# A change to a kernel

A Trainium2 kernel in raw Bass. Each change is traced through the code before it is run; then its result is given, and at the end why.

## The inputs

From the reference program:

~~~python
D_MODEL = 1024
BATCH = 1
SEQ = 256
DEPTH = 1
D_MIX = D_MODEL
N_MIXERS = 4
GROUP_W = D_MIX // N_MIXERS
HEAD_DIM = 64
N_HEADS_GROUP = GROUP_W // HEAD_DIM
QK_SCALE = HEAD_DIM ** -0.5
POOL_WINDOWS = (2, 4, 8, 16)
POOL_CH = GROUP_W // len(POOL_WINDOWS)
MAX_WINDOW = 16
RWKV_DECAY_LORA = 64
RWKV_A_LORA = 64
RWKV_GATE_LORA = 128
RWKV_COLS = 3 * GROUP_W + RWKV_DECAY_LORA + RWKV_A_LORA + RWKV_GATE_LORA
RWKV_GN_EPS = 64e-5
GLA_GATE_LORA = 16
GLA_GATE_TAU = 16.0
GLA_COLS = 4 * GROUP_W + GLA_GATE_LORA
CHUNK = 64
D_IN = GROUP_W + 4 * GROUP_W + RWKV_COLS + GLA_COLS
D_FF = 2816
NORM_EPS = 1e-6
GATE_FLOOR = 1e-30
DEPTH_2 = 2
N_A = DEPTH_2 // 2
N_B = DEPTH_2 - N_A
LRU_WIDTH = D_MODEL
LRU_BLOCKS = 4
LRU_BW = LRU_WIDTH // LRU_BLOCKS
CONV_W = 4
LRU_C = 8.0
N_HEADS = 16
D_ATTN = N_HEADS * HEAD_DIM
Q_BLOCK = 128
EPS = 1e-6
_drawn_inputs = setup_inputs
def setup_inputs(seed=0):
    out = dict(first_inputs(seed))
    for name, value in second_inputs(seed + 1).items():
        if name != "x":
            out[name + "_2"] = value
    return out
def setup_inputs(seed=0):
    import zlib
    import numpy as np
    out = dict(_drawn_inputs(seed))
    spreads = {}
    factors = {'pool_b': 8.0,
     'rwkv_k_k': 4.322,
     'rwkv_ln_b': 8.0,
     'ffn1_norm_2': 8.0,
     'mix_norm_2': 4.854,
     'a_b_r_2': 8.0,
     'a_b_i_2': 8.0,
     'kv_norm_2': 14.572,
     'k_norm_2': 25.503,
     'q_norm_2': 24.534,
     'ffn2_norm_2': 8.0,
     'a_conv_b_2': 2.989}
    for name, (base, spread) in spreads.items():
        noise = np.random.default_rng([zlib.crc32(name.encode()), seed]).standard_normal(out[name].shape)
        drawn = base * np.exp(spread * noise) if base else spread * noise
        out[name] = __import__('jax').numpy.asarray(drawn.astype(out[name].dtype))
    for name, factor in factors.items():
        out[name] = (out[name] * factor).astype(out[name].dtype)
    return out
~~~

## The kernel

This version passes the check below. Parts that the changes do not touch are left out, as marked.

~~~python
import concourse.bass as bass
from concourse import mybir
from contextlib import ExitStack
import math
F32 = mybir.dt.float32
F32R = mybir.dt.float32r
U32 = mybir.dt.uint32
ALU = mybir.AluOpType
ACT = mybir.ActivationFunctionType
P = 128
SEQ = 256
D = 1024
KD = D // P
TB = SEQ // P
G = 256
FF = 2816
NFC = FF // P
HD = 64
QK_SCALE = HD ** -0.5
NORM_EPS = 1e-6
# ... lines 21 to 23 left out
CHUNK = 64
NCH = SEQ // CHUNK
LRU_C = 8.0
MASKED_OUT = -1e30
RING = 6
VERSIONS = 10
BLK = 1024
# ... lines 31 to 36 left out
HALF = D // 2
NEAR = HALF // P
PAIR = 2 * P
# ... lines 40 to 45 left out
GROUPS = [(0, 1, 2, 3), (4, 5, 6, 7), (8, 9, 10, 11), (12, 13, 14, 15), (16, 17, 18, 19), (20, 21)]
# ... lines 47 to 61 left out
RAW_ROWS = {"lru_out": 4, "attn_out": 2}
def plan_blocks():
    first, stored, kinds, at = {}, {}, [], 0
    def add(phase, names, in_hbm=None):
        nonlocal at
        first[phase], stored[phase] = len(kinds), at
        kinds.extend(names)
        at += in_hbm or len(names)
# ... lines 70 to 73 left out
    add("ffn_c", ffn_kinds(), 3 * NFC)
    add("lru_in", ["split_in"] * 8)
# ... lines 76 to 84 stand in the diff
FIRST, STORED, KINDS, NBLK = plan_blocks()
DVE_SPLITS = (0, 1, 2, 3, 5)
BEHIND_ROWS = {"ffn_b": "mix_out", "ffn_d": "lru_out", "ffn_f": "attn_out"}
# ... lines 88 to 92 left out
Y_BEFORE = {"mix_out": 0, "lru_out": Y_SPLIT[0], "attn_out": Y_SPLIT[0] + Y_SPLIT[1]}
# ... lines 94 to 107 left out
    at, out = 0, {}
# ... lines 109 to 112 left out
CONST_AT, NCONST = const_offsets()
FIRST_CONSTS = sum(CONST_AT["all_ones"])
def tile_bank(i, spare):
    if i < 4:
        return 4 + i
# ... lines 118 to 124 stand in the diff
    return i
def lru_branch_block(i):
    return FIRST["lru_mid"] + LRU_ORDER.index(4 + i)
MIX_IN_ORDER = (25, 26, 21, 22, 19, 20, 23, 24) + tuple(range(9)) + (17, 18) + tuple(range(9, 17))
MIX_BANKS = (6, 7, 0, 1, 6, 7, 0, 1) + (6, 7) * 10
def mix_taken_before(p):
    earlier = [i for i in range(p) if MIX_BANKS[i] == MIX_BANKS[p]]
# ... lines 132 to 137 stand in the diff
    return n % RING
def nth(n):
    return n // RING + 1
def is_split(n):
    return KINDS[n] not in ("in", "lru", "rows")
def columns_of(n):
    return HALF if KINDS[n] in ("near", "far_short") else BLK
SPLITS_SO_FAR = [sum(is_split(m) for m in range(n % RING, n + 1, RING)) for n in range(NRING)]
def nth_split(n):
    return SPLITS_SO_FAR[n]
# ... lines 148 to 155 left out
class Chain:
    def __init__(self, engine, sem):
        self.engine, self.sem, self.count = engine, sem, 0
    def __call__(self, ins):
        ins.then_inc(self.sem, 1)
        self.count += 1
        self.engine.wait_ge(self.sem, self.count)
def build(nc, x_in, blocks, consts, out):
    ctx = ExitStack()
    with ctx:
        def sb(name, shape, dt=F32):
            return ctx.enter_context(nc.sbuf_tensor(name, shape, dt))
        def sem(name):
            return ctx.enter_context(nc.semaphore(name))
        raw = sb("raw", [P, RING, BLK])
        splits_at = nc.sbuf_base
        w_hi = sb("w_hi", [P, RING, BLK], F32R)
        w_lo = sb("w_lo", [P, RING, BLK], F32R)
        x = sb("x", [P, KD, SEQ])
        xn_at = nc.sbuf_base
        xn = sb("xn", [P, KD, 2, SEQ], F32R)
# ... lines 177 to 179 left out
        kv_in = nc.alloc_sbuf_tensor_at("kv_in", [P, KD, 2, SEQ], F32R, offset=kv_at)
# ... lines 181 to 184 left out
        cst = sb("cst", [P, NCONST])
        rstd = sb("rstd", [P, SEQ])
        rms = sb("rms", [P, SEQ])
        rstd_col = sb("rstd_col", [P, TB])
# ... lines 189 to 193 left out
        ps = ctx.enter_context(nc.psum_tensor("ps", [P, 8, 512], F32))
        HID = NFC * 2 * SEQ
        gate_up = arena[:, HID:HID + 2 * SEQ].rearrange("p (a b) -> p a b", a=2)
        gs = arena[:, HID + 2 * SEQ:HID + 3 * SEQ]
        squares_sum = arena[:, HID + 3 * SEQ:HID + 5 * SEQ]
# ... lines 199 to 203 left out
        def const(name, i=None, width=1):
            at, w = CONST_AT[name]
            if i is None:
                return cst[:, at:at + w]
            return cst[:, at + i * width:at + (i + 1) * width]
        arrived = [sem(f"arrived{s}") for s in range(RING)]
        hi_ready = [sem(f"hi_ready{s}") for s in range(RING)]
        lo_ready = [sem(f"lo_ready{s}") for s in range(RING)]
        used = [sem(f"used{s}") for s in range(RING)]
# ... lines 213 to 222 left out
        sum_ready = sem("sum_ready")
        total_ready = sem("total_ready")
        rms_ready = sem("rms_ready")
        first_rstd_ready = sem("first_rstd_ready")
        scaled_ready = sem("scaled_ready")
        rstd_ready = sem("rstd_ready")
        xn_hi_ready = sem("xn_hi_ready")
        xn_lo_ready = sem("xn_lo_ready")
# ... lines 231 to 237 left out
        dve_chain = sem("dve_chain")
# ... lines 239 to 251 left out
        def carve(at, *shape, of=None):
            size = 1
            for d in shape:
                size *= d
            piece = (arena if of is None else of)[:, at:at + size]
            if len(shape) == 2:
                return piece.rearrange("p (a b) -> p a b", a=shape[0])
            if len(shape) == 3:
                return piece.rearrange("p (a b c) -> p a b c", a=shape[0], b=shape[1])
            return piece
        def over(ap, n):
            return ap.unsqueeze(1).broadcast_to([ap.shape[0], n, ap.shape[1]])
        def flat(ap):
            return ap.rearrange("p a b -> p (a b)")
        def pair(b, n=8):
            return ps[:, b:b + 2, :].rearrange("p b (m s) -> p (b m) s", m=n // 2)
        def bank(b, n=2):
            return ps[:, b, :].rearrange("p (m s) -> p m s", m=n)
# ... lines 270 to 307 left out
        l_t, inv, inv_t, lak_t = (carve(2048 + 512 * i, 8, CHUNK, of=in_xn) for i in range(4))
# ... lines 309 to 311 left out
        state = [None] + [carve(4104 + 128 * i, 2, HD, of=in_splits) for i in range(3)]
# ... lines 313 to 315 left out
        ev = {name: sem(name) for name in (
            "proj_out gla_z gla_abs gla_ln gla_min gla_decay vt_done vt_out gla_qk sc_done sc_out o_done o_sq "
            "on_done on_root y_ready y_made y_hi y_lo lb_exp fn_done pool_ready pool_done folds "
            "qk_made qk_done qk_out far_out "
            "rw_mixed rw_lora_in rw_lora rw_iclr rw_rate rw_scan rw_cum rw_inv rw_g rw_kk_sq rw_kk_n rw_kk_max rw_kk_rn "
            "rw_dec rw_v rw_bonus_in rw_bonus rw_bonus_out rw_tok rw_tok_out rw_mat rw_mat_out rw_y rw_ym rw_z rw_z_out "
            "rw_lv rw_lv_out rw_wt rw_wt_out rw_ut rw_ut_out rw_u rw_u_out rw_st rw_st_out rw_o rw_o_out rw_mean rw_dev "
            "rw_var rw_gn_root").split()}
        def need(engine, name, value):
            engine.wait_ge(ev[name], value)
# ... lines 326 to 330 left out
        lru_a = carve(8216, KD, SEQ)
        lru_i = carve(10264, KD, SEQ)
# ... lines 333 to 341 stand in the diff
        stick = [carve(4096 + 768 * i, 6, P) for i in range(2)]
        pass_on = [carve(5632 + 774 * i, 6, P + 1) for i in range(2)]
        left = carve(7180, 6, P + 1)
        row_end = carve(11026, 6, P + 1)
        weights = [carve(7954 + 768 * i, 6, P) for i in range(2)]
# ... lines 347 to 356 stand in the diff
            sp.dma_start(cst[:, 0:FIRST_CONSTS], consts[:, 0:FIRST_CONSTS]).then_inc(gains_loaded, 16)
            sp.dma_start(raw[:, 0, :], blocks[0, :, :]).then_inc(arrived[0], 16)
            for a in range(4):
                sp.dma_start(x[:, 2 * a:2 * a + 2, :], x_in[:, 2 * a:2 * a + 2, :]).then_inc(x_loaded[a], 16)
            sp.dma_start(raw[:, 1, 0:HALF], blocks[1, :, 0:HALF]).then_inc(half_loaded, 16)
            sp.dma_start(raw[:, 1, HALF:], blocks[1, :, HALF:]).then_inc(arrived[1], 16)
            for n in range(2, RING):
                sp.dma_start(raw[:, n, :], blocks[n, :, :]).then_inc(arrived[n], 16)
            sp.dma_start(cst[:, FIRST_CONSTS:], consts[:, FIRST_CONSTS:]).then_inc(const_loaded, 16)
            def load(n, phase):
                before = n - RING
                if is_split(before):
                    sp.wait_ge(lo_ready[slot(n)], nth_split(before))
                else:
                    sp.wait_ge(used[slot(n)], nth(before))
                at, h0 = n - FIRST[phase], STORED[phase]
# ... lines 373 to 378 left out
                if KINDS[n] == "near":
                    c = NFC - 1 if at == NEAR_LAST else (at - 2 * LEAD) // 3 if at < near_block(FFN_STEPS) else at - near_block(FFN_STEPS) + FFN_STEPS
                    sp.dma_start(raw[:, slot(n), 0:HALF], blocks[h0 + stored_down(c), :, 0:HALF])\
                        .then_inc(arrived[slot(n)], 16)
                elif KINDS[n].startswith("far"):
                    i = 0 if at < NEAR_LAST else at - NEAR_LAST
                    group = GROUPS[i % len(GROUPS)]
                    start, stop = h0 + stored_down(group[0]), h0 + stored_down(group[-1]) + 1
                    cols = slice(HALF + PAIR * (i // len(GROUPS)), HALF + PAIR * (i // len(GROUPS) + 1))
# ... lines 388 to 393 stand in the diff
            for phase in ORDER:
                for n in range(max(FIRST[phase], RING), LAST[phase]):
                    load(n, phase)
            for a in range(4):
                sp.wait_ge(x_ready, 4 * (VERSIONS - 1) + a + 1)
                sp.dma_start(out[:, 2 * a:2 * a + 2, :], x[:, 2 * a:2 * a + 2, :]).then_inc(stored, 16)
            sp.wait_ge(stored, 16 * 4)
        @block.gpsimd
        def _(pool):
            def lo(n):
                pool.wait_ge(hi_ready[slot(n)], nth_split(n))
# ... lines 405 to 408 left out
                ins.then_inc(lo_ready[slot(n)], 1)
            def low_pieces(n, first):
# ... lines 411 to 414 left out
                ins.then_inc(lo_ready[slot(n)], 1)
            chain = Chain(pool, pool_chain)
            def mixer_tables():
                pool.wait_ge(const_loaded, 16)
                pool.wait_ge(rstd_ready, 2)
# ... lines 420 to 480 left out
        def _(act):
            chain = Chain(act, act_chain)
            state = {"next": 0, "norms": 0, "taken": 0}
            end = NRING
            def hi(n):
# ... lines 486 to 488 left out
                cols = slice(0, columns_of(n))
                nc.scalar.activation(w_hi[:, slot(n), cols], raw[:, slot(n), cols], ACT.Copy)\
                    .then_inc(hi_ready[slot(n)], 1)
            def hi_until(n):
                while state["next"] <= min(n, end - 1):
                    if is_split(state["next"]):
                        hi(state["next"])
                    state["next"] += 1
            def preload(func):
                chain(nc.scalar.activation(table[:, 0:4], table[:, 4:8], func))
            def norm(version, gains, then=ACT.Silu, after=None, behind=None):
                for a in range(4):
# ... lines 501 to 514 left out
                    nc.scalar.activation(squares(a, gains), pair_of_x(a), ACT.Square).then_inc(sq_ready, 1)
                    if version == 0:
                        hi_until(a + 1)
                preload(ACT.Sqrt)
# ... lines 519 to 524 stand in the diff
                if gains == "both":
                    act.wait_ge(scaled_ready, 1)
                    nc.scalar.activation(rms[:, :], scaled, ACT.Sqrt, scale=1.0 / D, bias=eps_squared[:, :]).then_inc(rms_ready, 1)
# ... lines 528 to 530 left out
                else:
                    nc.scalar.activation(rms[:, :], ps[:, 3, 0:SEQ], ACT.Sqrt, scale=1.0 / D, bias=const("norm_eps"))\
                        .then_inc(rms_ready, 1)
                if then:
                    preload(then)
            def norm_behind_rows(version, phase, gains):
                n0 = FIRST[phase]
                def square(a):
                    nc.scalar.activation(squares(a, gains), pair_of_x(a), ACT.Square).then_inc(sq_ready, 1)
# ... lines 540 to 549 left out
                act.wait_ge(total_ready, state["norms"])
                nc.scalar.activation(rms[:, :], ps[:, 3, 0:SEQ], ACT.Sqrt, scale=1.0 / D, bias=const("norm_eps"))\
                    .then_inc(rms_ready, 1)
# ... lines 553 to 675 left out
            def lru():
# ... lines 677 to 705 left out
                def gelu(half):
                    need(act, "lru_z", half + 1)
                    fours = slice(4 * half, 4 * half + 4)
                    nc.scalar.activation(gelu_z[:, fours, :], gelu_z[:, fours, :], ACT.Sigmoid,
                                         scale=2 * math.sqrt(2 / math.pi)).then_inc(ev["lru_gelu"], 1)
# ... lines 711 to 742 left out
                for i in range(RAW_ROWS["lru_out"], KD):
                    if i == KD - 1:
                        hi_until(FIRST["ffn_d"])
                    y_high("lru_out", lru_gate, i, "y_ready")
                hi_until(FIRST["ffn_d"] + 4)
# ... lines 748 to 792 stand in the diff
                    need(act, "at_z", c + 1)
                    z = ps[:, 2 * (c % 2):2 * (c % 2) + 2, 0:3 * P].rearrange("p b (m s) -> p b m s", m=3)
                    if c >= 2:
                        need(act, "at_w", c - 1)
                    for out_ap, scale in ((stick[c % 2][:, :, :], QK_SCALE), (pass_on[c % 2][:, :, 0:P], -QK_SCALE)):
                        ins = nc.scalar.activation(out_ap.rearrange("p (b m) s -> p b m s", b=2), z, ACT.Sigmoid, scale=scale)
                    ins.then_inc(ev["at_sig"], 1)
# ... lines 800 to 820 stand in the diff
                    y_high("attn_out", y, i, "at_y")
                hi_until(out_rows + 5)
                output(KD - 1)
# ... lines 824 to 831 left out
            steps = [
# ... lines 833 to 849 left out
        def _(v):
            chain = Chain(v, dve_chain)
            x_tiles, xn_tiles, sums_done, norms, roots = [0], [0], [0], [0], [0]
            def lo(n):
                v.wait_ge(hi_ready[slot(n)], nth_split(n))
                cols = slice(0, columns_of(n))
# ... lines 856 to 859 left out
            def low_halves(gains, a):
                for k in (2 * a, 2 * a + 1):
                    xn_tiles[0] += 1
                    v.wait_ge(xn_hi_ready, xn_tiles[0])
                    halves = halves_of(gains)
# ... lines 865 to 885 left out
                def add(a):
                    if a < 3:
                        v.wait_ge(acc_done, 3 * sums_done[0] + a + 1)
                    else:
                        v.wait_ge(used[slot(LAST[rows] - 1)], nth(LAST[rows] - 1))
                    nc.vector.scalar_tensor_tensor(pair_of_x(a), ps[:, a, :], scale, pair_of_x(a), ALU.mult, ALU.add)\
                        .then_inc(x_ready, 1)
                    x_tiles[0] += 1
                    v.wait_ge(x_ready, x_tiles[0])
# ... lines 895 to 932 left out
                def reciprocal(out_ap):
                    roots[0] += 1
                    v.wait_ge(rms_ready, roots[0])
                    return nc.vector.reciprocal(out_ap, rms[:, :])
# ... lines 937 to 974 left out
            def end_ffn(n0, scale, gains):
# ... lines 976 to 978 left out
                def add(a):
                    last = n0 + (near_block(NFC - 1), near_block(NFC - 1), far_block(5), far_block(11))[a]
                    b = (0, 2, 4, 0)[a]
                    v.wait_ge(used[slot(last)], nth(last))
                    of_x = x[:, 2 * a:2 * a + 2, :]
                    chain(nc.vector.scalar_tensor_tensor(of_x, ps[:, b:b + 2, 0:SEQ], scale, of_x, ALU.mult, ALU.add))
                    nc.vector.scalar_tensor_tensor(of_x, ps[:, b:b + 2, SEQ:], scale, of_x, ALU.mult, ALU.add)\
                        .then_inc(x_ready, 1)
                    x_tiles[0] += 1
                    v.wait_ge(x_ready, x_tiles[0])
# ... lines 989 to 1001 left out
                far_lo(10)
                add(2)
# ... lines 1004 to 1011 stand in the diff
                    chain(nc.vector.reciprocal(first_rstd, first_rstd))
                    return
# ... lines 1014 to 1019 left out
            def signal(ins, name):
                ins.then_inc(ev[name], 1)
                sent[name] = sent.get(name, 0) + 1
                v.wait_ge(ev[name], sent[name])
            sent = {}
            tt = nc.vector.tensor_tensor
            stt = nc.vector.scalar_tensor_tensor
            tsc = nc.vector.tensor_scalar
            def take(n, b, dst, scale=None):
                v.wait_ge(used[slot(n)], nth(n))
                src = ps[0:dst.shape[0], b, 0:SEQ]
                by = rstd[0:dst.shape[0], :]
                if scale is None:
                    ins = tt(dst, src, by, ALU.mult)
                else:
                    ins = stt(dst, src, scale, by, ALU.mult, ALU.mult)
                signal(ins, "proj_out")
# ... lines 1037 to 1316 left out
            def lru():
# ... lines 1318 to 1336 left out
                halves = [slice(0, 4), slice(4, 8)]
# ... lines 1338 to 1387 left out
                    if i > 4:
                        y_low("lru_out", lru_gate, i - 1)
# ... lines 1390 to 1419 stand in the diff
                    chain(nc.vector.memset(buf[:, :, P:], 0.0))
                    for j in range(2):
# ... lines 1422 to 1426 left out
                nc.vector.tensor_copy(mask_ident, const("ident"))
                for m in range(2):
# ... lines 1429 to 1467 stand in the diff
                    y_low("attn_out", y, i)
                lo(FIRST["attn_out"] + 5)
# ... lines 1470 to 1484 left out
            steps = [
# ... lines 1486 to 1500 left out
        def _(pe):
# ... lines 1502 to 1513 left out
            def feature_tiles(tiles, after_norm=None, between=None, in_halves=False):
                for k in range(KD):
                    if after_norm is not None:
                        pe.wait_ge(xn_lo_ready, KD * SPLIT_NORMS.index(after_norm) + k + 1)
                    for n, b in tiles:
# ... lines 1519 to 1522 left out
                        wh, wl = (w[:, slot(n), k * P:k * P + P] for w in (w_hi, w_lo))
# ... lines 1524 to 1563 left out
                        ins = nc.tensor.matmul(ps[:, 3, at:at + SEQ], const("all_ones"), of[:, half * SEQ:half * SEQ + SEQ],
                                               start=half == 0 and at == 0, stop=half == halves - 1 and of is parts[-1][0])
# ... lines 1566 to 1687 left out
                        ins = nc.tensor.transpose(bank(b)[:, t, c * P:c * P + P], src[:, c, t * P:t * P + P], const("ident"))
# ... lines 1689 to 1713 left out
            def projections(n0, norm, total, spare):
                before = taken[0]
                taken[0] += total
                together = 2 if norm == "g_lru" else 4
                todo = iter(range(together, total))
                def products(tiles, **when):
                    if norm in DIRECT_GAINS:
                        direct_tiles(tiles, **when)
                    else:
                        head_tiles(tiles, kv_in if norm == "g_kv" else xn, **when)
                products([(n0 + i, ps[:, 4 + i, 0:SEQ]) for i in range(together)], after_norm=norm,
                         between=(3, total_squares) if together == 4 else (KD - 2, lambda: total_squares(2)))
                def tile(count=1):
                    for _ in range(count):
                        i = next(todo)
                        if tile_before(i, spare):
                            need(pe, "proj_out", before + tile_before(i, spare))
                        if tile_bank(i, spare) == 3:
                            pe.wait_ge(rstd_ready, norms[0])
                        products([(n0 + i, ps[:, tile_bank(i, spare), 0:SEQ])])
                return tile
# ... lines 1735 to 1742 left out
            def mixer_one():
                n0 = FIRST["mix_in"]
                order = iter(range(2, 27))
                def tile(count=1):
                    for _ in range(count):
                        p = next(order)
                        if mix_taken_before(p):
                            need(pe, "proj_out", mix_taken_before(p))
                        direct_tiles([(n0 + p, ps[:, MIX_BANKS[p], 0:SEQ])])
# ... lines 1752 to 1930 left out
                for closes, lhs, rhs in ((False, u, mrb_t), (True, v_tok, mrk_t)):
                    for t in range(TB):
                        for c in range(2):
                            for e in range(2):
                                for j in range(2):
                                    own, cols = slice(CHUNK * e, CHUNK * e + CHUNK), slice(c * P + HD * j, c * P + HD * j + HD)
# ... lines 1937 to 1956 left out
            def lru():
                before = taken[0]
                projections(FIRST["lru_in"], "g_lru", KD, LRU_SPARE)(KD - 2)
                def gates(b):
                    n = lru_gates_block(b)
                    need(pe, "lru_xc", 2 * b + 2)
                    pe.wait_ge(arrived[slot(n)], 16 * nth(n))
                    for half in range(2):
                        i = 2 * b + half
                        need(pe, *(("proj_out", before + i + 1) if i < 4 else ("lru_ri", i - 3)))
                        for gate in range(2):
                            where = bank(4 + i % 4)[:, gate, :]
# ... lines 1969 to 1971 left out
                        ins.then_inc(used[slot(n)] if half else ev["lru_gates_done"], 1)
# ... lines 1973 to 1984 left out
                need(pe, "proj_out", before + KD + 4)
                for i in range(RAW_ROWS["lru_out"]):
                    need(pe, "y_ready", i + 1)
# ... lines 1988 to 2046 stand in the diff
                    for j, rows in halves:
                        mm(ps[:, b + j, 0:2 * P], q_t[rows, c, P:], k_t[rows, c, :], start=True, stop=False)
                    for j, rows in halves:
                        mm(ps[:, b + j, 2 * P:3 * P], q_t[rows, c, 0:P], k_t[rows, c, 0:P], start=False, stop=False)
                    if c == 0:
                        need(pe, "at_mask", 1)
                    for j in range(2):
                        ins = mm(ps[:, b + j, P:3 * P], mask_ident, mask_twice, start=False, stop=True)
                    ins.then_inc(ev["at_z"], 1)
# ... lines 2056 to 2062 stand in the diff
                    heads = [(slice(HD * j, HD * j + HD), slice(c * P + HD * j, c * P + HD * j + HD), 3 * j) for j in range(2)]
                    for rows, cols, m in heads:
                        mm(o[rows, P:], v_heads[:, 0, cols], w[:, m, :], start=True, stop=False)
                    for rows, cols, m in heads:
                        mm(o[rows, P:], v_heads[:, 1, cols], w[:, m + 1, :], start=False, stop=True)
                    for rows, cols, m in heads:
                        ins = mm(o[rows, 0:P], v_heads[:, 0, cols], w[:, m + 2, :], start=True, stop=True)
                    ins.then_inc(ev["at_o"], 1)
                def rows(i, outputs=range(KD)):
# ... lines 2072 to 2098 stand in the diff
                    for j in range(2):
# ... lines 2100 to 2113 stand in the diff
                weighted_values(KD - 1)
                rows(1, range(4, KD))
                for i in range(RAW_ROWS["attn_out"], KD):
                    output_rows("attn_out", i)
            steps = [
# ... lines 2119 to 2134 left out
def lay_out(inp):
    import numpy as np
    def features(w, cols=None):
# ... lines 2138 to 2150 left out
    mix_in = np.concatenate([ga, gl[:, :4 * G], hg[:, G:2 * G], hg[:, :G], hg[:, 2 * G:], pool, rw], 1)
# ... lines 2152 to 2159 left out
    blocks = np.concatenate([
# ... lines 2161 to 2166 left out
    cst = np.zeros((P, NCONST), np.float32)
    def put(name, a):
        at, w = CONST_AT[name]
# ... lines 2170 to 2210 left out
    inv = np.float32(1) / np.minimum(np.arange(SEQ)[None, :] + 1, windows[:, None]).astype(np.float32)
# ... lines 2212 to 2231 left out
~~~

## The check

Each version is built for the chip and then run in the instruction-level simulator with its race detector on. The run must end, and the outputs must be finite and agree with the reference within bounds. A version can fail by a data race, a semaphore race, a deadlock, NaN or inf, wrong values, a read of memory that it has not written, or a refusal by the build. The simulator fills memory that was never written with NaN and refuses most reads of bytes that still belong to an earlier tile.

## Change 1, to the kernel above

~~~diff
--- before.py
+++ after.py
@@ -76,9 +76,9 @@
     add("lru_mid", ["split_in" if at >= 4 else "lru" for at in LRU_ORDER])
     add("lru_out", ["rows"] * RAW_ROWS["lru_out"] + ["split_out"] * (8 - RAW_ROWS["lru_out"]))
     add("ffn_d", ffn_kinds(), 3 * NFC)
-    add("kv", ["split_in"] * 8 + ["split_rows"] * 8)
+    add("kv", ["split_cols"] * 8 + ["split_rows"] * 8)
     add("ffn_e", ffn_kinds(), 3 * NFC)
-    add("q_in", ["split_in"] * 8)
+    add("q_in", ["split_cols"] * 8)
     add("attn_out", ["rows"] * RAW_ROWS["attn_out"] + ["split_out"] * (8 - RAW_ROWS["attn_out"]))
     add("ffn_f", ffn_kinds(), 3 * NFC)
     return first, stored, kinds, at
@@ -118,7 +118,7 @@
     return i - 4 if i < 4 + spare else 4 + (i - 4 - spare) % 4
 def tile_before(i, spare):
     return 0 if i < 4 + spare else i - 3 - (spare if i < 8 + spare else 0)
-LRU_SPARE, HEADS_SPARE = 4, 2
+LRU_SPARE = 4
 def lru_gates_block(b):
     return FIRST["lru_mid"] + LRU_ORDER.index(b)
 def branch_bank(i):
@@ -132,6 +132,7 @@
     return earlier[-1] + 1 if earlier else 0
 MIX_OUT_ORDER = ((4, 6), (5, 7), (0, 0), (1, 1), (6, 4), (7, 5), (2, 2), (3, 3))
 DIRECT_GAINS = ("g_mix",)
+TOKEN_NORMS = ("g_kv", "g_attn")
 TWO_SUMS = ("both", "g_lru")
 SPLIT_NORMS = ("g_ffn_a", "g_ffn_b", "both", "g_lru", "g_ffn_d", "g_kv", "g_ffn_e", "g_attn", "g_ffn_f")
 def slot(n):
@@ -333,9 +334,10 @@
         lru_h = carve(12312, KD, SEQ)
         lru_t = carve(14360, KD, SEQ)
         sp = sb("sp", [P, 4, KD])
-        raw_heads = carve(0, KD, SEQ)
-        q_inv = sb("q_inv", [P, 4, TB, 2, 2])
-        sq_heads = [carve(at, 2, SEQ) for at in (9490, 10258, 11800, 12312)]
+        heads_tok = carve(0, TB, D)
+        heads_inv = sb("heads_inv", [P, 2, TB, 8])
+        heads_eps = sb("heads_eps", [P, TB])
+        sq_heads = [carve(at, 2 * SEQ) for at in (9490, 10258, 11800, 12312)]
         q_t = carve(2048, KD, SEQ)
         k_t = carve(13004, KD, SEQ)
         v_heads = carve(15052, TB, D)
@@ -347,10 +349,14 @@
         weights_t = [carve(9490 + 768 * i, 6, P) for i in range(2)]
         mask_ident, mask_twice = kv_in[:, 0, 0, 0:P], kv_in[:, 1, 0, 0:2 * P]
         for name in ("lru_abs lru_ln lru_xc lru_sq lru_z lru_gelu lru_gates_done lru_ri lru_sp lru_a lru_m lru_root "
-                     "heads_sq heads_n heads_root heads_ready q_sums q_root q_inv v_out at_z at_mask at_sig at_w at_wt "
-                     "at_wt_out at_o at_y col_done col_out").split():
+                     "heads_sq heads_sums heads_root heads_unit heads_turned heads_ready v_out at_z at_mask at_sig at_w at_wt "
+                     "at_wt_out at_o at_y").split():
             ev[name] = sem(name)
-        TAKEN_BEFORE = {"mix_in": 0, "lru_in": 27, "kv": 27 + 2 * KD, "q_in": 27 + 3 * KD}
+        TAKEN_BEFORE = {"mix_in": 0, "lru_in": 27}
+        def token_bank(half, t):
+            return 4 + 2 * half + t
+        def token_tiles(b):
+            return ps[:, b, :].rearrange("p (o m) -> p o m", m=P)
         block = ctx.enter_context(nc.Block())
         @block.sync
         def _(sp):
@@ -388,6 +394,10 @@
                     sp.dma_start(raw[:, slot(n), 0:PAIR * len(group)].rearrange("p (o m) -> p o m", m=PAIR),
                                  blocks[start:stop:(3 if len(group) == 4 else 1), :, cols].rearrange("o p m -> p o m"))\
                         .then_inc(arrived[slot(n)], 16)
+                elif KINDS[n] == "split_cols":
+                    start, cols = h0 + 4 * (at // 4), slice(PAIR * (at % 4), PAIR * (at % 4) + PAIR)
+                    sp.dma_start(raw[:, slot(n), :].rearrange("p (o m) -> p o m", m=PAIR),
+                                 blocks[start:start + 4, :, cols].rearrange("o p m -> p o m")).then_inc(arrived[slot(n)], 16)
                 else:
                     sp.dma_start(raw[:, slot(n), :], blocks[h0 + at, :, :]).then_inc(arrived[slot(n)], 16)
             sp.wait_ge(half_lo, 1)
@@ -519,6 +529,8 @@
                 if behind:
                     hi_until(behind)
                 state["norms"] += 1
+                if gains in TOKEN_NORMS:
+                    return
                 if gains in FFN_OF:
                     take_low(FFN_OF[gains], FIRST["ffn_" + "abcdef"[FFN_OF[gains]]], 0)
                 act.wait_ge(total_ready, state["norms"])
@@ -748,45 +760,56 @@
             def y_high(phase, tiles, i, made):
                 need(act, made, i + 1)
                 nc.scalar.activation(xn[:, i, 0, :], tiles[:, i, :], ACT.Copy).then_inc(ev["y_hi"], 1)
-            def heads_square(k, a):
-                need(act, "proj_out", TAKEN_BEFORE["kv" if k == 1 else "q_in"] + 2 * a + 2)
-                nc.scalar.activation(sq_heads[a][:, :, :], raw_heads[:, 2 * a:2 * a + 2, :], ACT.Square)\
-                    .then_inc(ev["heads_sq"], 1)
-            def heads_root(k, a):
-                need(act, "heads_n", 4 * (k - 1) + a + 1)
-                nc.scalar.activation(sq_heads[a][:, :, :], bank(4 + a if k == 1 else 2 + a % 2), ACT.Sqrt, scale=1.0 / HD,
-                                     bias=const("norm_eps")).then_inc(ev["heads_root"], 1)
+            def heads_square(u, n0):
+                last = n0 + 4 * (u % 2) + 3
+                act.wait_ge(used[slot(last)], nth(last))
+                for t in range(TB):
+                    nc.scalar.activation(sq_heads[2 * (u % 2) + t], ps[:, token_bank(u % 2, t), :], ACT.Square)\
+                        .then_inc(ev["heads_sq"], 1)
+            def heads_root(u):
+                for t in range(TB):
+                    need(act, "heads_sums", 2 * u + t + 1)
+                    ins = nc.scalar.activation(heads_inv[:, u % 2, t, :], heads_inv[:, u % 2, t, :], ACT.Sqrt, scale=1.0 / HD,
+                                               bias=heads_eps[:, t:t + 1])
+                ins.then_inc(ev["heads_root"], 1)
+            def heads_take(u, t, dst, by):
+                need(act, "heads_turned", 2 * u + t + 1)
+                half = u % 2
+                nc.scalar.activation(dst[:, 4 * half:4 * half + 4, t * P:t * P + P], token_tiles(token_bank(half, t)), ACT.Copy,
+                                     scale=const(by)).then_inc(ev["heads_ready"], 1)
             def shared_kv():
                 n0 = FIRST["kv"]
                 for a in range(4):
                     hi_until(n0 + 5 + a)
                     high_halves("g_ffn_e", a)
-                for a in range(4):
-                    heads_square(1, a)
-                    hi_until(n0 + 9 + a)
-                for a in range(4):
-                    heads_root(1, a)
-                    hi_until(n0 + 13 + a)
+                act.wait_ge(total_ready, state["norms"])
+                nc.scalar.activation(rstd_col[:, :], ps[:, 3, 0:TB], ACT.Sqrt, scale=1.0 / D, bias=const("norm_eps"))\
+                    .then_inc(rms_ready, 1)
+                heads_square(0, n0)
+                hi_until(n0 + 9)
+                heads_root(0)
+                hi_until(n0 + 12)
+                for t in range(TB):
+                    heads_take(0, t, k_t, "k_norm")
+                hi_until(n0 + 13)
+                heads_square(1, n0)
+                hi_until(n0 + 14)
+                heads_root(1)
+                hi_until(n0 + 16)
+                for t in range(TB):
+                    heads_take(1, t, k_t, "k_norm")
                 hi_until(n0 + 2 * KD + 4)
                 act.wait_ge(used[slot(n0 + 2 * KD - 1)], nth(n0 + 2 * KD - 1))
-                need(act, "col_out", 1)
+                act.wait_ge(rstd_ready, state["norms"])
                 for t in range(TB):
                     ins = nc.scalar.activation(v_heads[:, t, :], ps[:, 2 * t:2 * t + 2, :].rearrange("p b s -> p (b s)"),
                                                ACT.Copy, scale=rstd_col[:, t:t + 1])
                 ins.then_inc(ev["v_out"], 1)
             def attention():
-                out_rows = FIRST["attn_out"]
-                hi_until(FIRST["q_in"] + KD - 1)
-                def token_roots(first, last):
-                    need(act, "q_sums", last + 1)
-                    nc.scalar.activation(q_inv[:, first:last + 1, :, :, :].rearrange("p a t i j -> p (a t i j)"),
-                                         ps[:, 7 if first == 3 else 2, 8 * first:8 * last + 8],
-                                         ACT.Sqrt, scale=1.0 / HD, bias=const("norm_eps")).then_inc(ev["q_root"], 1)
-                heads_square(2, 0)
-                heads_square(2, 1)
-                token_roots(0, 1)
-                heads_square(2, 2)
-                token_roots(2, 2)
+                n0, out_rows = FIRST["q_in"], FIRST["attn_out"]
+                hi_until(n0 + KD - 1)
+                heads_square(2, n0)
+                heads_root(2)
                 preload(ACT.Sigmoid)
                 need(act, "at_mask", 1)
                 def sigmoids(c):
@@ -800,21 +823,27 @@
                 def output(c):
                     need(act, "at_o", c + 1)
                     nc.scalar.activation(y[:, c, :], bank(6 + c % 2)[:, 0, :], ACT.Copy).then_inc(ev["at_y"], 1)
-                sigmoids(0)
-                sigmoids(1)
-                heads_square(2, 3)
-                token_roots(3, 3)
-                preload(ACT.Sigmoid)
-                for c in range(KD):
-                    if c + 2 < KD:
-                        sigmoids(c + 2)
+                def take_weights(c):
                     need(act, "at_wt", c + 1)
                     nc.scalar.activation(weights_t[c % 2][:, :, :].rearrange("p (b m) s -> p b (m s)", b=2),
                                          ps[:, 4:6, 0:3 * P], ACT.Copy).then_inc(ev["at_wt_out"], 1)
+                heads_take(2, 0, q_t, "q_norm")
+                sigmoids(0)
+                sigmoids(1)
+                preload(ACT.Sqrt)
+                heads_square(3, n0)
+                heads_root(3)
+                preload(ACT.Sigmoid)
+                take_weights(0)
+                sigmoids(2)
+                heads_take(3, 0, q_t, "q_norm")
+                for c in range(1, KD):
+                    if c + 2 < KD:
+                        sigmoids(c + 2)
+                    take_weights(c)
                     if c == KD - 1:
                         hi_until(out_rows + 4)
-                    if c:
-                        output(c - 1)
+                    output(c - 1)
                     if c == KD - 2:
                         hi_until(out_rows + 3)
                 for i in (2, 3):
@@ -1004,8 +1033,12 @@
                 prepare(2)
                 add(3)
                 prepare(3)
-                if gains:
+                if gains and gains not in TOKEN_NORMS:
                     inverse_root(gains)
+            def token_norm(gains):
+                norms[0] += 1
+                v.wait_ge(total_ready, norms[0])
+                return nc.vector.tensor_scalar(heads_eps[:, :], ps[:, 3, 0:TB], NORM_EPS / D, NORM_EPS * NORM_EPS, ALU.mult, ALU.add)
             def gain_x(a):
                 if a < 0:
                     v.wait_ge(first_rstd_ready, 1)
@@ -1390,30 +1423,40 @@
                 lo(FIRST["lru_out"] + 6)
                 y_low("lru_out", lru_gate, 7)
                 lo(FIRST["lru_out"] + 7)
-            def heads_take(n0, a):
-                for i in (2 * a, 2 * a + 1):
-                    take(n0 + i, tile_bank(i, HEADS_SPARE), raw_heads[:, i, :])
-            def heads_finish(k, a, dst, by):
-                need(v, "heads_root", 4 * (k - 1) + a + 1)
-                both = slice(2 * a, 2 * a + 2)
-                chain(nc.vector.reciprocal(sq_heads[a][:, :, :], sq_heads[a][:, :, :]))
-                signal(stt(dst[:, both, :], raw_heads[:, both, :], const(by), sq_heads[a][:, :, :], ALU.mult, ALU.mult),
-                       "heads_ready")
+            def heads_sums(u):
+                for t in range(TB):
+                    need(v, "heads_sq", 2 * u + t + 1)
+                    signal(nc.vector.tensor_reduce(heads_inv[:, u % 2, t, :], sq_heads[2 * (u % 2) + t].rearrange("p (g s) -> p g s", s=HD),
+                                                   axis=mybir.AxisListType.X, op=ALU.add), "heads_sums")
+            def heads_unit(u):
+                half = u % 2
+                need(v, "heads_root", u + 1)
+                inv = heads_inv[:, half, :, :].rearrange("p t g -> p (t g)")
+                chain(nc.vector.reciprocal(inv, inv))
+                for t in range(TB):
+                    by = heads_inv[:, half, t, :].unsqueeze(2).broadcast_to([P, 8, HD])
+                    signal(tt(heads_tok[:, t, HALF * half:HALF * half + HALF].rearrange("p (g s) -> p g s", s=HD),
+                              ps[:, token_bank(half, t), :].rearrange("p (g s) -> p g s", s=HD), by, ALU.mult), "heads_unit")
+            def heads_take(u, t, dst, by):
+                need(v, "heads_turned", 2 * u + t + 1)
+                half = u % 2
+                tsc(dst[:, 4 * half:4 * half + 4, t * P:t * P + P], token_tiles(token_bank(half, t)), const(by), None, ALU.mult)\
+                    .then_inc(ev["heads_ready"], 1)
             def shared_kv():
                 n0 = FIRST["kv"]
                 lo(n0 + 5)
-                heads_take(n0, 0)
-                heads_take(n0, 1)
                 for a in range(4):
                     low_halves("g_ffn_e", a)
+                chain(token_norm("g_kv"))
+                heads_sums(0)
+                heads_unit(0)
+                roots[0] += 1
+                v.wait_ge(rms_ready, roots[0])
+                nc.vector.reciprocal(rstd_col[:, :], rstd_col[:, :]).then_inc(rstd_ready, 1)
                 lo(n0 + 9)
-                need(v, "col_done", 1)
-                signal(nc.vector.tensor_copy(rstd_col[:, :], ps[:, 3, 0:TB]), "col_out")
-                heads_take(n0, 2)
-                heads_take(n0, 3)
+                heads_sums(1)
+                heads_unit(1)
                 lo(n0 + 13)
-                for a in range(4):
-                    heads_finish(1, a, k_t, "k_norm")
             def attention():
                 n0 = FIRST["q_in"]
                 for buf in pass_on:
@@ -1429,39 +1472,22 @@
                     ins = nc.vector.tensor_copy(mask_twice[:, m * P:m * P + P], const("not_before"))
                 signal(ins, "at_mask")
                 lo(n0 + 5)
-                def take_query(i):
-                    take(n0 + i, tile_bank(i, HEADS_SPARE), raw_heads[:, i, :])
-                def invert(nth_root, first, last):
-                    need(v, "q_root", nth_root)
-                    roots = q_inv[:, first:last + 1, :, :, :].rearrange("p a t i j -> p (a t i j)")
-                    signal(nc.vector.reciprocal(roots, roots), "q_inv")
-                def scaled_queries(a):
-                    need(v, "heads_n", 4 + a + 1)
-                    both = slice(2 * a, 2 * a + 2)
-                    signal(stt(q_t[:, both, :], raw_heads[:, both, :], const("q_norm"), bank(6 + a % 2), ALU.mult, ALU.mult),
-                           "heads_ready")
-                for i in range(5):
-                    take_query(i)
-                invert(1, 0, 1)
-                take_query(5)
-                scaled_queries(0)
-                scaled_queries(1)
-                take_query(6)
-                invert(2, 2, 2)
+                token_norm("g_attn").then_inc(rstd_ready, 1)
+                v.wait_ge(rstd_ready, norms[0])
+                heads_sums(2)
+                heads_unit(2)
+                heads_take(2, 1, q_t, "q_norm")
                 for c in range(KD):
-                    if c == 1:
-                        take_query(7)
-                        scaled_queries(2)
+                    if c == 2:
+                        heads_sums(3)
+                        heads_unit(3)
+                        heads_take(3, 1, q_t, "q_norm")
                     need(v, "at_sig", c + 1)
                     chain(nc.vector.tensor_tensor_scan(flat(left)[:, ::-1], flat(pass_on[c % 2])[:, ::-1],
                                                        flat(row_end)[:, ::-1], 1.0, ALU.mult, ALU.add))
                     if c >= 2:
                         need(v, "at_wt", c - 1)
                     signal(tt(weights[c % 2][:, :, :], stick[c % 2][:, :, :], left[:, :, 1:], ALU.mult), "at_w")
-                    if c == 1:
-                        invert(3, 3, 3)
-                    if c == 2:
-                        scaled_queries(3)
                 for i in (2, 3, 4):
                     lo(FIRST["attn_out"] + i)
                 for i in (2, 3):
@@ -1988,59 +2014,56 @@
                     add_direct(FIRST["lru_out"] + i, lru_gate[:, i, :], start=i == 0)
                 for i in range(RAW_ROWS["lru_out"], KD):
                     output_rows("lru_out", i)
-            def heads_squares(k, a):
-                need(pe, "heads_sq", 4 * (k - 1) + a + 1)
-                if a >= 2 and k == 2:
-                    need(pe, "heads_root", 4 + a - 1)
-                mm(ps[:, 4 + a if k == 1 else 2 + a % 2, :], const("head_ones"), flat(sq_heads[a]), start=True, stop=True)\
-                    .then_inc(ev["heads_n"], 1)
+            def token_totals():
+                norms[0] += 1
+                pe.wait_ge(sum_ready, norms[0])
+                for t in range(TB):
+                    ins = mm(ps[:, 3, t:t + 1], squares_sum[:, t * P:t * P + P], const("all_ones")[:, 0:1], start=True, stop=True)
+                ins.then_inc(total_ready, 1)
+            def token_steps(n0, halves, half, steps, after_norm=None):
+                for k in steps:
+                    n = n0 + 4 * half + k // 2
+                    if after_norm is not None:
+                        pe.wait_ge(xn_lo_ready, KD * SPLIT_NORMS.index(after_norm) + k + 1)
+                    if k % 2 == 0:
+                        pe.wait_ge(lo_ready[slot(n)], nth_split(n))
+                    wh, wl = (w[:, slot(n), :].rearrange("p (o k m) -> p k o m", k=2, m=P)[:, k % 2] for w in (w_hi, w_lo))
+                    for t in range(TB):
+                        where, tok = token_tiles(token_bank(half, t)), slice(t * P, t * P + P)
+                        mm(where, halves[:, k, 0, tok], wh, start=k == 0, stop=False)
+                        mm(where, halves[:, k, 0, tok], wl, start=False, stop=False)
+                        ins = mm(where, halves[:, k, 1, tok], wh, start=False, stop=k == KD - 1)
+                    if k % 2:
+                        ins.then_inc(used[slot(n)], 1)
+            def turn(u, t):
+                need(pe, "heads_unit", 2 * u + t + 1)
+                half = u % 2
+                for i in range(4):
+                    at = HALF * half + i * P
+                    ins = nc.tensor.transpose(ps[:, token_bank(half, t), i * P:i * P + P], heads_tok[:, t, at:at + P], const("ident"))
+                ins.then_inc(ev["heads_turned"], 1)
             def shared_kv():
                 n0 = FIRST["kv"]
-                before = taken[0]
-                tile = projections(n0, "g_kv", KD, HEADS_SPARE)
-                tile(2)
+                token_steps(n0, kv_in, 0, range(7), "g_kv")
+                token_totals()
+                token_steps(n0, kv_in, 0, (7,), "g_kv")
+                token_steps(n0, kv_in, 1, range(6))
+                turn(0, 0)
+                turn(0, 1)
+                token_steps(n0, kv_in, 1, (6, 7))
                 pe.wait_ge(rstd_ready, norms[0])
-                for t in range(TB):
-                    ins = mm(ps[:, 3, t:t + 1], rstd[0:1, t * P:t * P + P], const("all_ones")[0:1, 0:1], start=True, stop=True)
-                ins.then_inc(ev["col_done"], 1)
-                tile(2)
-                need(pe, "col_out", 1)
-                need(pe, "proj_out", before + 6)
                 for k in range(KD):
                     rows_tile(n0 + KD + k, kv_in[:, k, :, :], start=k == 0, stop=k == KD - 1)
-                    if 1 <= k < 5:
-                        need(pe, "proj_out", before + KD)
-                        heads_squares(1, k - 1)
+                    if k == 2:
+                        turn(1, 0)
+                        turn(1, 1)
+                need(pe, "heads_ready", 4)
             def attention():
                 n0 = FIRST["q_in"]
-                before = taken[0]
-                tile = projections(n0, "g_attn", KD, HEADS_SPARE)
-                def token_squares(a):
-                    need(pe, "heads_sq", 4 + a + 1)
-                    if a == 3:
-                        need(pe, "heads_ready", 4 + 2)
-                    for t in range(TB):
-                        for i in range(2):
-                            at = 8 * a + 4 * t + 2 * i
-                            ins = mm(ps[:, 7 if a == 3 else 2, at:at + 2], sq_heads[a][:, i, t * P:t * P + P], const("head_ones")[:, 0:P:HD],
-                                     start=True, stop=True)
-                    ins.then_inc(ev["q_sums"], 1)
-                def over_features(a):
-                    need(pe, "q_inv", max(a, 1))
-                    if a >= 2:
-                        need(pe, "heads_ready", 4 + a - 1)
-                    for i in range(2):
-                        for t in range(TB):
-                            for j in range(2):
-                                ins = mm(ps[HD * j:HD * j + HD, 6 + a % 2, i * SEQ + t * P:i * SEQ + t * P + P],
-                                         q_inv[:, a, t, i, j:j + 1].broadcast_to([P, HD]), const("ident"), start=True, stop=True)
-                    ins.then_inc(ev["heads_n"], 1)
                 def logits(c):
-                    need(pe, "heads_ready", 4 + c // 2 + 1)
-                    if c == 0:
-                        need(pe, "proj_out", before + 6)
+                    need(pe, "heads_ready", 6 if c < 4 else 8)
                     if c == 1:
-                        need(pe, "q_root", 2)
+                        pe.wait_ge(rstd_ready, norms[0])
                     if c >= 2:
                         need(pe, "at_sig", c - 1)
                     b, halves = 2 * (c % 2), [(j, slice(HD * j, HD * j + HD)) for j in range(2)]
@@ -2056,7 +2079,7 @@
                 def weighted_values(c):
                     need(pe, "at_wt_out", c + 1)
                     if c < 2:
-                        need(pe, "heads_ready", 4 + 3 + c)
+                        need(pe, "heads_ready", 8)
                     else:
                         need(pe, "at_y", c - 1)
                     o, w = bank(6 + c % 2)[:, 0, :], weights_t[c % 2]
@@ -2072,27 +2095,7 @@
                     need(pe, "at_sig", KD)
                     need(pe, "at_y", i + 1)
                     add_direct(FIRST["attn_out"] + i, y[:, i, :], start=i == 0, stop=i == KD - 1, outputs=outputs)
-                def unused_products(count):
-                    for _ in range(count):
-                        mm(ps[:, 4, 0:SEQ], const("ident"), cst[:, CONST_AT["level"][0]:CONST_AT["level"][0] + SEQ], start=True, stop=True)
-                tile()
-                token_squares(0)
-                token_squares(1)
-                tile()
-                over_features(0)
-                over_features(1)
-                tile()
-                token_squares(2)
-                logits(0)
-                logits(1)
-                tile()
-                over_features(2)
-                need(pe, "proj_out", before + KD)
-                logits(2)
-                token_squares(3)
-                logits(3)
-                unused_products(2)
-                for c in range(KD):
+                def turn_weights(c):
                     need(pe, "at_w", c + 1)
                     if c:
                         need(pe, "at_wt_out", c)
@@ -2100,14 +2103,31 @@
                         for m in range(3):
                             ins = nc.tensor.transpose(ps[:, 4 + j, m * P:m * P + P], weights[c % 2][:, 3 * j + m, :], const("ident"))
                     ins.then_inc(ev["at_wt"], 1)
-                    if c == 1:
-                        over_features(3)
+                token_steps(n0, xn, 0, range(7), "g_attn")
+                token_totals()
+                token_steps(n0, xn, 0, (7,), "g_attn")
+                token_steps(n0, xn, 1, range(3))
+                turn(2, 0)
+                turn(2, 1)
+                token_steps(n0, xn, 1, (3,))
+                logits(0)
+                token_steps(n0, xn, 1, (4,))
+                logits(1)
+                token_steps(n0, xn, 1, (5, 6, 7))
+                logits(2)
+                turn_weights(0)
+                logits(3)
+                turn(3, 0)
+                turn(3, 1)
+                for c in range(1, KD):
+                    turn_weights(c)
                     if c == KD - 1:
                         rows(0, range(4, KD))
-                    if c:
-                        weighted_values(c - 1)
+                    weighted_values(c - 1)
                     if c == KD - 2:
                         rows(0, range(4))
+                    if c == 1:
+                        logits(4)
                     if c + 4 < KD:
                         logits(c + 4)
                 rows(1, range(4))
~~~

### Trace

1. The hunks, in order.
   - The first 8 `kv` and 8 `q_in` blocks become `split_cols`, still full width and split.
   - `HEADS_SPARE` goes and `TOKEN_NORMS` arrives.
   - New SBUF: `heads_tok` (arena 0..2048), `heads_inv`, `heads_eps`. `sq_heads` pieces become flat.
   - Event names change and `token_bank` gives 4..7.
   - SP gets a strided load.
   - ACT `norm` returns early for `g_kv` and `g_attn`.
   - ACT heads work and the attention order are rewritten.
   - DVE `end_ffn` skips `inverse_root` for these gains. `token_norm`, `heads_sums`, `heads_unit` and `heads_take` are added.
   - PE gets `token_totals`, `token_steps`, `turn` and a new attention order.

2. Does the new load deliver the right weights? At=5 gives start=h0+4 and columns 256..512 of blocks 4..7, which are k tiles 2 and 3. PE for half=1, k=2 uses `n0 + 4 * half + k // 2` = n0+5 and takes k%2=0 from `(o k m)`, with o=4, k=2, m=128. At k=7, half 1, it takes block n0+7, second half. The product is [128 tokens, 4x128], one 512-word bank. The layout agrees.

3. Is the algebra right? The product is q without rstd. Dividing by sqrt(mean q² + eps/rstd²) needs eps·total/D + eps², and `tensor_scalar` computes exactly that with `NORM_EPS / D` and `NORM_EPS * NORM_EPS`. `token_totals` reads only the first 256 columns of `squares_sum`. `total_squares(2)` is used for `g_lru`, one of `TWO_SUMS`, and the plain call served these two norms, so a folded sum is what the printed lines indicate.

4. Do overlapping arena pieces collide? `squares_sum` is 11264+768=12032..12544, across `sq_heads[2]` (11800..12312) and `sq_heads[3]` (12312..12824). These are written for u=1 and u=3 after `used` of n0+7, which PE issues after `token_totals`. The Trainium skill's TensorE page states that matmuls complete in program order, so the old bytes have been read. `heads_tok` ends where `q_t` starts. Closed.

5. Can `shared_kv` deadlock?
   - ACT squares after used[n0+3], and `hi_until(n0+9)` needs that same use.
   - `heads_root(0)` needs sums 1 and 2, which DVE makes before `heads_unit(0)`.
   - `hi_until(n0+12)` needs used[n0+6], issued by `range(6)` before `turn(0, 0)`.
   - `turn` needs units 1 and 2, released by root 1.
   - `heads_root(1)` comes after hi n0+14, which needs used[n0+8]. The first row tile gives it after `rstd_ready`, which DVE sends before `lo(n0+9)`.
   - `turn(1, 0)` follows k=2 and needs unit 3, released by root 2.

   No cycle. `heads_ready` reaches 4.

6. Can `attention` deadlock, or mistake a count?
   - `heads_ready` goes 4 to 6 by ACT (2,0) and DVE (2,1). ACT's (3,0) needs turned 7, which PE does only after logits(0), itself waiting for 6. So 6 has only one meaning.
   - `logits(2)` waits at_sig 1, `turn_weights(0)` waits at_w 1, `logits(3)` waits at_sig 2, and `turn(3, 0)` waits unit 7, which DVE makes at c=2 after finishing c=0 and 1.
   - ACT supplies squares 7 and 8 after sigmoids(1), using n0+7 already consumed.
   - `logits(4)` needs at_sig 3, and sigmoids(2) stands before ACT's (3,0) take. `logits(5)` needs at_sig 4 from loop c=1.
   - In the last trip c=7, `turn_weights(7)` needs at_w 8 and at_wt_out 7, both from earlier work.

   No cycle.

7. Are PSUM banks reused safely? In attention ACT takes bank 4 and DVE bank 5, then 6 and 7. PE overwrites 4 and 5 after `heads_ready` 6, and 6 and 7 after 8. `logits(1)` enters banks 2 and 3 after `rstd_ready`, behind the DVE read of bank 3. Row tiles in kv wait on `rstd_ready`, which follows both readers. One pair is loose: in kv, ACT's `rstd_col` Sqrt and DVE's `chain(token_norm("g_kv"))` both read `ps[:, 3, 0:TB]` after the same `total_ready`, with DVE waiting on `rms_ready` only later. The Trainium skill's PSUM page counts simultaneous reads by two engines of a bank and quadrant as a collision. Whether the simulator's detector flags two reads is not settled by the printed lines. It remains a possible fault.

8. Are the norm counters balanced? PE adds to `norms[0]` once per token norm, DVE in `token_norm`, and ACT in `norm` before its return. `rms_ready` is raised once in kv and matched by `roots[0] += 1`; neither side touches it in attention. `rstd_ready` rises once in each. Balanced.

9. Who still reads the removed result, the broadcast `rstd`? Previously `end_ffn` ended with `inverse_root(gains)`, which for `g_kv` left the inverse root in `rstd`; the old kv then transposed `rstd[0:1, ...]` into a column. Now `if gains and gains not in TOKEN_NORMS` skips it, and only `rstd_col` is written. Does any later phase want the value? The order is ffn_d, kv, ffn_e, and kv does not update x. `VERSIONS = 10` fits ten updates of x: six FFNs, mix_out, lru_out, attn_out and `gain_x`. So kv and ffn_e share one x and one root.

10. Could ffn_e get the scale another way? Its halves are prepared inside `shared_kv` by `high_halves("g_ffn_e", a)`, before ACT's `total_ready` wait, so they carry the gain without the inverse root. SiLU is not scale-free, so the gate needs rstd per token on the free axis, the shape of `rstd`. No printed new line writes that tile between ffn_d's norm and ffn_e. A fresh sum is unlikely: `sq_heads[2]` and `sq_heads[3]` destroy `squares_sum` during kv. The FFN body and step lists are left out, so the reading line itself is unseen. The attention side is fine, since `attn_out` is followed by its own norm.

11. What would the stale tile do? `rstd` was written for the x before ffn_d, so it is finite and memory is initialised. Waits on the `rstd_ready` count pass, because `rstd_col`'s increment replaces the old one. ffn_e would scale each token by the root of an older x, and the residual carries it into the output as a finite error.

12. Weighing. Layout, algebra, counters and waits close. The stale `rstd` for ffn_e is present on every schedule if the hidden FFN reads it, as the structure implies. The bank 3 read pair is only possible. The forecast is finite wrong values, with a PSUM conflict as the alternative.

Verdict before the run: it gives wrong values (chance of passing: 36 in 100).

### Result

The version failed with a data race.

~~~text
PsumBankConflict: PSUM bank conflict (core 0): DVE READ(ps) and the earlier Activation READ(ps) both use PSUM bank 3, partitions 0-31, and nothing orders them: the earlier instruction is Activation instruction #724 and engine DVE is only synchronized with Activation instructions through #723.
Prior Instruction I-4252 : ACT Activation wait:S[total_ready]>=7 out=[dt.float32@rstd_col_set:[[2, 128], [1, 2]]] in=[dt.float32@ps_set+1536:[[4096, 128], [1, 2]], dt.float32@cst_set+88:[[4934, 128], [1, 1]], 0.0009765625, 0] func=ActivationFunctionType.Sqrt  update:S[rms_ready]++1
Current Instruction I-7368 : DVE TensorScalarPtr wait:S[total_ready]>=7 out=[dt.float32@heads_eps_set:[[2, 128], [1, 2]]] in=[dt.float32@ps_set+1536:[[4096, 128], [1, 2]], 0.0000000009765625, 0.000000000001] op0=AluOpType.mult reverse0=False op1=AluOpType.add reverse1=False apply_transpose=False is_tensor_scalar_addr=False is_scalar_tensor_tensor=False is_tensor_tensor_scan=False negate_second_output=False  update:S[dve_chain]++1
~~~

## Trying a fix

Step 7's loose pair is the fault: both `total_ready` >= 7 reads, Activation #724 and DVE's `token_norm("g_kv")`, need ordering, so `rms_ready` must come first. Steps 9 to 11 name the likely second fault: no broadcast `rstd` for ffn_e, so kv must rebuild it beside `rstd_col`.

~~~diff
--- before.py
+++ after.py
@@ -784,4 +784,5 @@
                     high_halves("g_ffn_e", a)
                 act.wait_ge(total_ready, state["norms"])
+                nc.scalar.activation(rms[:, :], ps[:, 3, SEQ:2 * SEQ], ACT.Sqrt, scale=1.0 / D, bias=const("norm_eps"))
                 nc.scalar.activation(rstd_col[:, :], ps[:, 3, 0:TB], ACT.Sqrt, scale=1.0 / D, bias=const("norm_eps"))\
                     .then_inc(rms_ready, 1)
@@ -1448,10 +1449,12 @@
                 for a in range(4):
                     low_halves("g_ffn_e", a)
+                roots[0] += 1
+                v.wait_ge(rms_ready, roots[0])
                 chain(token_norm("g_kv"))
                 heads_sums(0)
                 heads_unit(0)
-                roots[0] += 1
-                v.wait_ge(rms_ready, roots[0])
+                chain(nc.vector.reciprocal(rstd[:, :], rms[:, :]))
                 nc.vector.reciprocal(rstd_col[:, :], rstd_col[:, :]).then_inc(rstd_ready, 1)
+                v.wait_ge(rstd_ready, norms[0])
                 lo(n0 + 9)
                 heads_sums(1)
@@ -2015,9 +2018,11 @@
                 for i in range(RAW_ROWS["lru_out"], KD):
                     output_rows("lru_out", i)
-            def token_totals():
+            def token_totals(broadcast=False):
                 norms[0] += 1
                 pe.wait_ge(sum_ready, norms[0])
                 for t in range(TB):
                     ins = mm(ps[:, 3, t:t + 1], squares_sum[:, t * P:t * P + P], const("all_ones")[:, 0:1], start=True, stop=True)
+                if broadcast:
+                    ins = mm(ps[:, 3, SEQ:2 * SEQ], const("all_ones"), squares_sum[:, 0:SEQ], start=True, stop=True)
                 ins.then_inc(total_ready, 1)
             def token_steps(n0, halves, half, steps, after_norm=None):
@@ -2046,5 +2051,5 @@
                 n0 = FIRST["kv"]
                 token_steps(n0, kv_in, 0, range(7), "g_kv")
-                token_totals()
+                token_totals(True)
                 token_steps(n0, kv_in, 0, (7,), "g_kv")
                 token_steps(n0, kv_in, 1, range(6))
~~~

DVE now reads bank 3 only after both ACT roots, and `rms_ready` depends on nothing DVE does after `low_halves`, so no cycle appears. PE overwrites bank 3 after `rstd_ready`, behind every reader. Semaphore totals stay the same apart from `dve_chain`, which counts itself. The broadcast sum uses columns 256 to 511 and leaves the two token sums intact. The remaining risks are the hidden fold of `squares_sum` and hidden users of `rstd`. Chance of passing: 66 in 100.

The patched version passed the check.

The run confirms that the pair is ordered and the outputs agree; the patched version was not run on a chip. The wait cures the conflict and keeps the change, giving up the overlap of `token_norm("g_kv")` with ACT's roots. "`rms_ready` must come first" is too strong: ACT's read could instead wait for DVE's. The `rstd` hunks rest on left-out ffn_e lines, were not tested alone and are not proven.

## Why change 1 failed

The check's rule, which the Trainium skill's PSUM page shares, is that two engines on one bank and quadrant must be ordered, reads included. A common `total_ready` count releases both readers and orders neither. Before the change, the printed lines for `g_kv` and `g_attn` have only ACT read the total, for `rms`, and DVE's `reciprocal` works from `rms[:, :]`. DVE's own read of bank 3, into `rstd_col`, waited for `col_done`, which PE gave only after `rstd_ready`.

A chip could be harmed: that page measured `PSUM_COLLISION` for ScalarE and VectorE reads of one bank and quadrant, mostly with wrong data. It needs the reads to overlap in time, which is not run here.

The trace in hindsight. Step 7 found the exact pair and then left open whether two reads are flagged. The skill page it cited says reads against reads are included, and the check's races need only a missing order. Step 12 therefore misranked: the missing order is in the code on every schedule, so the pair was no mere possibility, and it comes before any comparison of outputs.

Steps 9 to 11 named a second fault, the stale broadcast `rstd` for ffn_e. The failing run stopped before it could show this, and the patched version rebuilds `rstd` in the same patch that orders the reads. No run had the order without the rebuilt tile, so the fault is likely, from the structure, but not shown. The arena ranges of step 4, 12032 to 12544 against 11800 to 12824, stand.

To carry over. When a change makes ScalarE and VectorE both access one PSUM bank and quadrant, look for a wait, or a chain of waits, that orders the two accesses with each other. Reads against reads count as a conflict too, and a common semaphore value that releases both gives no such order.
